# A change to a kernel

A Trainium2 kernel in Tile. Each change is traced through the code before it is run; then its result is given, and at the end why.

## The inputs

From the reference program:

~~~python
D_MODEL = 1024
BATCH = 1
SEQ = 256
DEPTH = 2
GRID_W = 64
CTX_LEN = 256
N_BRANCH = 3
MLA_HEADS = 8
MLA_Q_RANK = 384
MLA_KV_RANK = 256
MLA_NOPE = 64
MLA_ROPE = 32
MLA_V = 64
DIFF_HEADS = 4
DIFF_QK = 64
DIFF_V = 128
RET_HEADS = 4
RET_K = 64
RET_V = 128
RET_CHUNK = 128
BRANCH_W = 512
D_FF = 2816
N_MOD = 9
ROPE_BASE = 10000.0
Q_BLOCK = 128
EPS = 1e-6
PROJ_SIZES = (MLA_Q_RANK, MLA_KV_RANK, MLA_ROPE,
              DIFF_HEADS * 2 * DIFF_QK, DIFF_HEADS * 2 * DIFF_QK, DIFF_HEADS * DIFF_V,
              RET_HEADS * RET_K, RET_HEADS * RET_K, RET_HEADS * RET_V, RET_HEADS * RET_V,
              N_BRANCH * D_MODEL)
PROJ_DIM = sum(PROJ_SIZES)
kernel_name = 'hybrid_mla_diff_retention_trunk'
_drawn_inputs = setup_inputs
def setup_inputs(seed: int = 0) -> dict:
    key = jax.random.key(seed)
    ks = jax.random.split(key, 26)
    f32 = jnp.float32
    d, nl = D_MODEL, DEPTH
    def nrm(i, shape, scale):
        return jax.random.normal(ks[i], shape, f32) * scale
    def gain(i, shape):
        return 1.0 + 0.02 * jax.random.normal(ks[i], shape, f32)
    base_decay = jnp.log(-jnp.log1p(-jnp.exp2(-5.0 - jnp.arange(RET_HEADS, dtype=f32))))
    return {
        'x': nrm(0, (BATCH, SEQ, d), 1.0),
        'c': nrm(1, (BATCH, d), 1.0),
        'ctx': nrm(2, (BATCH, CTX_LEN, d), 1.0),
        'c_ctx': nrm(3, (d,), 1.0),
        'ada_w': nrm(4, (nl, d, N_MOD * d), 0.5 * d ** -0.5),
        'ada_b': nrm(5, (nl, N_MOD * d), 0.02),
        'norm_gain': gain(6, (nl, 3, d)),
        'ffn1_w1': nrm(7, (nl, d, D_FF), d ** -0.5),
        'ffn1_w3': nrm(8, (nl, d, D_FF), d ** -0.5),
        'ffn1_w2': nrm(9, (nl, D_FF, d), D_FF ** -0.5),
        'ffn2_w1': nrm(10, (nl, d, D_FF), d ** -0.5),
        'ffn2_w3': nrm(11, (nl, d, D_FF), d ** -0.5),
        'ffn2_w2': nrm(12, (nl, D_FF, d), D_FF ** -0.5),
        'w_in': nrm(13, (nl, d, PROJ_DIM), d ** -0.5),
        'mla_q_norm': gain(14, (nl, MLA_Q_RANK)),
        'mla_w_qb': nrm(15, (nl, MLA_Q_RANK, MLA_HEADS * (MLA_NOPE + MLA_ROPE)), MLA_Q_RANK ** -0.5),
        'mla_kv_norm': gain(16, (nl, MLA_KV_RANK)),
        'mla_w_kvb': nrm(17, (nl, MLA_KV_RANK, MLA_HEADS * (MLA_NOPE + MLA_V)), MLA_KV_RANK ** -0.5),
        'diff_lambda': nrm(18, (nl, 4, DIFF_QK), 0.1),
        'diff_norm': gain(19, (nl, DIFF_V)),
        'ret_decay': base_decay + 0.05 * jax.random.normal(ks[20], (nl, 2, RET_HEADS), f32),
        'ret_norm': gain(21, (nl, RET_V)),
        'w_branch': nrm(22, (nl, N_BRANCH, BRANCH_W, d), BRANCH_W ** -0.5),
        'w_out': nrm(23, (nl, d, d), d ** -0.5),
        'final_norm': gain(24, (d,)),
    }
def setup_inputs(seed=0):
    import zlib
    import numpy as np
    out = dict(_drawn_inputs(seed))
    spreads = {}
    factors = {'norm_gain': 5.802,
     'mla_q_norm': 8.0,
     'mla_kv_norm': 8.0,
     'diff_norm': 54.358,
     'ret_norm': 8.0,
     'final_norm': 8.084}
    for name, (base, spread) in spreads.items():
        noise = np.random.default_rng([zlib.crc32(name.encode()), seed]).standard_normal(out[name].shape)
        drawn = base * np.exp(spread * noise) if base else spread * noise
        out[name] = jnp.asarray(drawn.astype(out[name].dtype))
    for name, factor in factors.items():
        out[name] = (out[name] * factor).astype(out[name].dtype)
    return out
~~~

## The kernel

This version passes the check below. Parts that the changes do not touch are left out, as marked.

~~~python
import heapq
import math
from collections import deque
from contextlib import ExitStack, nullcontext
import numpy as np
import concourse.bacc as bacc
import concourse.bass as bass
import concourse.tile as tile
from concourse import bass_utils, mybir
F32 = mybir.dt.float32
F32R = mybir.dt.float32r
BF16 = mybir.dt.bfloat16
AF = mybir.ActivationFunctionType
ALU = mybir.AluOpType
AX = mybir.AxisListType
ET = mybir.EngineType
D = 1024
KD = 8
SEQ = 256
CTX = 256
T = SEQ + CTX
DEPTH = 2
DFF = 2816
NFF = DFF // 128
FF_GROUPS = ((0, 8), (8, 15), (15, 22))
NMOD = 9
EPS = 1e-6
STRASSEN = ((1, 0),)
ST_GROUPS = ((0, 6), (6, 12), (12, 16), (16, 22))
GRID_W = 64
ROPE_BASE = 10000.0
RET_ORDER = [*range(0, 16), *range(32, 48), *range(16, 32), *range(48, 64)]
BW = 512
MLA_SCALE = 96 ** -0.5
GAP_DIFF = (1200, 1500)
GAP_RET = 6000
GAP_MLA = 2600
SLACK_DIFF = 2500
SLACK_MLA = 1500
LAG = (1500, 3000)
WARMTH = (5, 6, 7)
STEP = 700
WARM = 8
PIECE = 256
HOLD = 4
EST = 1.2
DEEP = (2, 2, 2)
AT = (1, 3)
KEEP = (2, 1, 1, 4, 2, 4, 2)
HOOK = (2.2, 0.9)
ALL = slice(0, 128)
HX = slice(0, SEQ)
HC = slice(SEQ, T)
SM_GAIN = 0
SM_ADAB = 24
SM_QN = SM_ADAB + 72
SM_KVN = SM_QN + 3
SM_DN = SM_KVN + 2
SM_RN = SM_DN + 1
SM_DEC = SM_RN + 1
SM_LAM = SM_DEC + 8
SM_FIN = SM_LAM + 256
SM_W = SM_FIN + 8
FM_DIFF_Q, FM_DIFF_K, FM_RET_Q, FM_RET_K, FM_RET_G, FM_P0, FM_P1, FM_GATE = 0, 4, 8, 10, 12, 16, 19, 21
N_FM = 45
CB_ID = 0
CB_SEL = 128
CB_DC, CB_DS, CB_RC, CB_RS, CB_MC, CB_MS = (136 + 256 * i for i in range(6))
CB_POS = 136 + 256 * 6
CB_W = CB_POS + 8
class Builder:
    TAGS = {"sq": ("a", 2, T), "mod": ("a", 2, T), "silu": ("b", 2, T), "th": ("b", 2, T), "on": ("b", 2, T),
            "gg": ("c", 3, T), "PT": ("c", 3, T), "junk": ("c", 3, T), "P": ("p", 4, T), "acc": ("acc", 2, T), "tail": ("b", 2, T), "s1": ("a", 2, T), "sw": ("a", 2, T), "sv": ("kc", 1, T), "su": ("b", 2, T),
            "kctx": ("kc", 1, T), "krope": ("kc", 1, T), "diag": ("diag", 2, 128), "zr": ("d", 2, SEQ),
            "kd": ("d", 2, SEQ), "rt": ("e", 2, SEQ), "state": ("e", 2, SEQ),
            "lamj": ("diag", 2, 128)}
    def __init__(self, ctx, tc, a):
        self.tc, self.nc, self.a = tc, tc.nc, a
        mk = lambda name, bufs, **kw: ctx.enter_context(tc.tile_pool(name=name, bufs=bufs, **kw))
# ... lines 80 to 87 left out
        self.ps_mm = mk("ps_mm", 3, space=bass.MemoryType.PSUM)
        self.ps_s = mk("ps_s", 2, space=bass.MemoryType.PSUM)
        self.ps_t = mk("ps_t", 2, space=bass.MemoryType.PSUM)
        self.ps_o = mk("ps_o", 1, space=bass.MemoryType.PSUM)
        self.dp = mk("dp", 2, space=bass.MemoryType.DRAM)
        self.clock = {"pe": 0.0, "dve": 0.0, "act": 0.0}
        self.events = []
        self.seq = 0
        self.busy = False
        self.fillq = deque()
        self.adaq = iter(())
        self.owed = 0.0
    def tick(self, ns):
        self.clock["pe"] += ns
        if self.busy:
            return
        while self.events and self.events[0][0] <= self.clock["pe"]:
            self.fire()
    def fire(self):
        t, _, fn = heapq.heappop(self.events)
        self.clock["pe"] = max(self.clock["pe"], t)
        self.busy = True
        fn()
        self.busy = False
    def at(self, t, fn):
        heapq.heappush(self.events, (max(t, self.clock["pe"]), self.seq, fn))
        self.seq += 1
    def est(self, eng, ns, after):
        self.clock[eng] = max(self.clock[eng], after) + ns * EST + 60
        return self.clock[eng]
    def fill_step(self):
        while self.fillq:
            if next(self.fillq[0], self) is self:
                self.fillq.popleft()
            else:
                return True
        return False
    def advance(self):
        if self.events and self.events[0][0] <= self.clock["pe"]:
            self.fire()
        elif not self.fill_step():
            if not self.events:
                return False
            self.fire()
        return True
    def until(self, cond):
        while not cond():
            if not self.advance():
                raise RuntimeError("nothing left to do")
    def until_t(self, t):
        while self.clock["pe"] < t:
            if not (self.events and self.events[0][0] <= t) and not self.fillq:
                self.clock["pe"] = t
                return
            self.advance()
    def drain(self, fills=False):
        while self.events or (fills and self.fillq):
            self.advance()
    def gap(self, ns):
        t = self.clock["pe"] + ns
        while self.clock["pe"] < t and self.fill_step():
            pass
    def pair(self, name, dt=F32R, pool=None):
        return (pool or self.qkv).tile([128, 2, T], dt, tag="pair", name=name)
    def mm_bank(self):
        return self.ps_mm.tile([128, T], F32, tag="mm", name="mm")
    def s_bank(self):
        return self.ps_s.tile([128, T], F32, tag="s", name="s")
    def t_bank(self):
        return self.ps_t.tile([128, T], F32, tag="t", name="t")
    def o_bank(self):
        return self.ps_o.tile([128, T], F32, tag="o", name="o")
    def tmp(self, name, dt=F32):
        tag, bufs, w = self.TAGS[name]
        return self.tp.tile([128, w * (2 if dt == BF16 else 1)], dt, tag=tag, name=name, bufs=bufs)
    def small(self, w, tag, bufs=3):
        return self.sp.tile([128, w], F32, tag=tag, name=tag, bufs=bufs)
    def unit(self, src, n=1024, big=False, pool=False):
        nc = self.nc
        raw = self.rawp.tile([128, 1024], F32, tag="raw", name="raw")
        nc.sync.dma_start(raw[:, :n], src)
        if big:
            hi, lo = (self.qkv.tile([128, 1024], F32R, tag="pair", name="wx") for _ in range(2))
        else:
            hi, lo = (self.wp.tile([128, 1024], F32R, tag=g, name=g) for g in ("whi", "wlo"))
# ... lines 173 to 179 left out
    def mm(self, out, lhsT, rhs, start=True, stop=True, **kw):
        self.nc.tensor.matmul(out, lhsT=lhsT, rhs=rhs, start=start, stop=stop, **kw)
        return max(214.0, out.shape[-1] * 1.67)
    def mm3(self, out, sh, sl, mh, ml, start, stop, **kw):
        nc = self.nc
        nc.tensor.matmul(out, lhsT=sl, rhs=mh, start=start, stop=False, **kw)
        nc.tensor.matmul(out, lhsT=sh, rhs=ml, start=False, stop=False, **kw)
        nc.tensor.matmul(out, lhsT=sh, rhs=mh, start=False, stop=stop, **kw)
        return 3 * max(107.0, out.shape[-1] * 0.422)
    def gemm(self, out, w, acts, cols, m=128, off=0):
        hi, lo = w
        nk = len(acts)
        c = 0.0
        for k, p in enumerate(acts):
            ws = slice(off + k * m, off + (k + 1) * m)
            c += self.mm3(out[:, cols], hi[:, ws], lo[:, ws], p[:, 0, cols], p[:, 1, cols], k == 0, k == nk - 1)
            if k % 2 == 1 or k == nk - 1:
                self.tick(c)
                c = 0.0
                yield
    def run(self, g):
        for _ in g:
            pass
    def consts(self):
        nc, a, cp = self.nc, self.a, self.cp
        cb = cp.tile([128, CB_W], F32, name="cb")
        self.cb = cb
        self.ident = cb[:, CB_ID:CB_ID + 128]
        self.ones = cp.tile([128, 128], F32, name="ones")
        nc.vector.memset(self.ones, 1.0)
        nc.scalar.activation(self.small(1, "lut", 1), self.ones[:, 0:1], AF.Silu)
        self.ct = cp.tile([128, KD, 2], F32, name="ct")
        nc.scalar.dma_start(self.ct, a["ct"])
        self.sm = [cp.tile([128, SM_W], F32, name=f"sm{l}") for l in range(DEPTH)]
        self.neghalf = cp.tile([128, 4], F32, name="neghalf")
        nc.gpsimd.memset(self.neghalf, -0.5)
        self.mods = [cp.tile([128, 2, NMOD, KD], F32, name=f"mods{l}") for l in range(DEPTH)]
        self.gs = [cp.tile([128, 2, 3, KD], F32, name=f"gs{l}") for l in range(DEPTH)]
    def load_x(self):
        self.xT = []
        for k in range(KD):
            t = self.xp.tile([128, T], F32, tag="x", name="x")
            self.nc.sync.dma_start(t, self.a["xc"][k])
            self.xT.append(t)
        self.nc.sync.dma_start(self.cb[:, 0:CB_DC], self.a["consts"][:, 0:CB_DC])
        self.nc.sync.dma_start(self.sm[0], self.a["smalls"][0])
    def late_consts(self):
        nc, a = self.nc, self.a
        nc.sync.dma_start(self.cb[:, CB_DC:], a["consts"][:, CB_DC:])
        for l in range(1, DEPTH):
            nc.sync.dma_start(self.sm[l], a["smalls"][l])
    def cond(self, queue):
        nc = self.nc
        out = []
        for s in range(2):
            t = self.qkv.tile([128, 1024], F32, tag="pair", name="cond")
            queue.dma_start(t, self.a["cvec"][s].to_broadcast([128, 1024]))
            nc.scalar.activation(t, t, AF.Silu)
            out.append(t)
        return out
    def ada_dot(self, l, m, k, raw, cond, streams):
        junk = self.tmp("junk", BF16)
        for s in streams:
            self.nc.vector.scalar_tensor_tensor(out=junk, in0=raw, scalar=1.0, in1=cond[s], op0=ALU.mult, op1=ALU.mult,
                                                accum_out=self.mods[l][:, s, m, k:k + 1])
    def ada(self, l, mods, cond):
        nc, a = self.nc, self.a
        M, sm = self.mods[l], self.sm[l]
        self.araw = [self.qkv.tile([128, 1024], F32, tag="pair", name="araw") for _ in range(2)]
        for m in mods:
            ns = (0,) if l == DEPTH - 1 and m > 4 else (0, 1)
            for k in range(KD):
                raw = self.araw[k % 2]
                nc.sync.dma_start(raw, a["ada"][l, m, k])
                self.ada_dot(l, m, k, raw, cond, ns)
                if k < KD - 1:
                    yield len(ns)
            for s in ns:
                d = M[:, s, m, :]
                nc.vector.tensor_tensor(out=d, in0=d, in1=sm[:, SM_ADAB + m * KD:SM_ADAB + (m + 1) * KD], op=ALU.add)
                if m in (1, 4, 7):
                    j = m // 3
                    nc.vector.scalar_tensor_tensor(out=self.gs[l][:, s, j, :], in0=d, scalar=1.0,
                                                   in1=sm[:, SM_GAIN + j * KD:SM_GAIN + (j + 1) * KD],
                                                   op0=ALU.add, op1=ALU.mult)
                elif m in (2, 5, 8):
                    nc.vector.tensor_scalar_mul(d, d, 0.5)
            yield len(ns)
    def hook(self, n):
        self.owed += 2 * n
        while self.owed > 0:
            d = next(self.adaq, None)
            if d is None:
                self.owed = 0.0
                return
            self.owed -= d
    def sumsq(self, acc, chunk, cols, first, tail=None):
        nc = self.nc
        if tail is not None:
            nc.scalar.activation(tail[:, cols], chunk[:, cols], AF.Square)
        elif first:
            nc.scalar.activation(acc[:, cols], chunk[:, cols], AF.Square)
        else:
            sq = self.tmp("sq")
            nc.scalar.activation(sq[:, cols], chunk[:, cols], AF.Square)
            nc.vector.tensor_tensor(out=acc[:, cols], in0=acc[:, cols], in1=sq[:, cols], op=ALU.add)
    def rstd(self, sums, n, scale, tag):
        nc = self.nc
        ms = self.small(4, "ms")
        nc.vector.tensor_scalar(out=ms[:, :n], in0=sums, scalar1=scale, scalar2=EPS, op0=ALU.mult, op1=ALU.add)
        r = self.small(4, tag)
        nc.gpsimd.tensor_tensor(out=r[:, :n], in0=ms[:, :n], in1=self.neghalf[:, :n], op=ALU.pow)
        return r
    def spread(self, R, r, n):
        c = 0.0
        for b in range(n):
            c += self.mm(R[:, b * 128:(b + 1) * 128], r[:, b:b + 1].to_broadcast([128, 128]), self.ident)
        return c
    def norm_chain(self, acc, nfeat, cols, apply, lag=1300, tail=None, warm=None):
        nc = self.nc
        n = (cols.stop - cols.start) // 128
        def busy(i):
            if warm:
                o = self.o_bank()
                for _ in range(warm[i]):
                    self.mm(o[:, 0:128], self.ones, self.ident)
# ... lines 306 to 320 left out
        def bcast(r):
            R = self.t_bank()
            self.tick(self.spread(R, r, n))
            busy(2)
            apply(R)
        self.at(self.clock["pe"] + lag, sums)
    def modulate(self, out, chunk, R, gs, sh, cols, keep=None):
        nc = self.nc
        n = cols.stop - cols.start
# ... lines 330 to 340 left out
    def split(self, out, src, cols):
        nc = self.nc
        hi, lo = out[:, 0, cols], out[:, 1, cols]
        nc.scalar.copy(hi, src[:, cols])
        nc.vector.tensor_tensor(out=lo, in0=src[:, cols], in1=hi.bitcast(F32), op=ALU.subtract)
    def start_norm(self, l, j, acc, s, cols, tail, stash=False):
        if s == 0:
            self.hn = [self.pair("h", pool=self.hp) for _ in range(KD)]
            self.hready = [0, 0]
            self.stash = [self.pair("stash", F32) for _ in range(KD // 2)] if stash else None
        def apply(R):
            def one(k):
                self.modulate(self.hn[k], self.xT[k], R, self.gs[l][:, s, j, k:k + 1],
                              self.mods[l][:, s, 3 * j, k:k + 1], cols,
                              self.stash[k // 2][:, k % 2, cols] if stash else None)
                self.hready[s] = k + 1
                if k + 1 < KD:
                    self.at(self.clock["pe"] + STEP, lambda: one(k + 1))
            one(0)
        self.norm_chain(acc, D, cols, apply, LAG[s], tail, WARMTH if (l, j) == (DEPTH - 1, 2) else None)
    def out_phase(self, getw, acts, l, gm, halves, acc, after, pre, each=None, begin=0):
        nc = self.nc
        cols = slice(halves[0][1].start, halves[-1][1].stop)
        ns = 3 if len(halves) == 2 and after else 0
        tail = self.tmp("tail") if acc is not None else None
        def evac(c, ps, s, hc):
            nc.vector.scalar_tensor_tensor(out=self.xT[c][:, hc], in0=ps[:, hc], scalar=self.mods[l][:, s, gm, c:c + 1],
                                           in1=self.xT[c][:, hc], op0=ALU.mult, op1=ALU.add)
            if acc is not None:
                self.sumsq(acc, self.xT[c], hc, c == 0, tail if c == KD - 1 else None)
            if each is not None:
                each(c)
# ... lines 373 to 406 left out
    def first_units(self, srcs):
        got = []
        def pre(i):
            if i == 0:
                got.extend(self.unit(x, big=True) for x in srcs[:2])
            else:
                got.extend(self.unit(x) for x in srcs[2:])
        return got, pre
    def ff_evac(self, pa, pb, cols):
        nc = self.nc
        t = self.tmp("silu")
        nc.scalar.activation(t[:, cols], pa[:, cols], AF.Silu)
        gg = self.tmp("gg")
        nc.vector.tensor_tensor(out=gg[:, cols], in0=t[:, cols], in1=pb[:, cols], op=ALU.mult)
        gt = self.pair("g")
        self.split(gt, gg, cols)
        return gt
    def ff_units(self, l, i):
        return [self.a["w13"][l, i, f, j] for f in range(2) for j in range(2)]
    def token_forms(self, l, j):
        nc = self.nc
        M = self.mods[l]
        X, C = M[:, 0, 3 * j, :], M[:, 1, 3 * j, :]
# ... lines 430 to 433 left out
        add = nc.vector.scalar_tensor_tensor
        at = lambda k, cols: self.stash[k // 2][:, k % 2, cols]
        def cut(out, q, cols, sign):
            src = self.stash[q][:, :, cols]
            hi, lo = (out[:, i, :].rearrange("p (k t) -> p k t", k=2) for i in range(2))
            nc.scalar.activation(hi, src, AF.Copy, scale=sign)
            add(out=lo, in0=src, scalar=sign, in1=hi.bitcast(F32), op0=ALU.mult, op1=ALU.subtract)
# ... lines 441 to 452 left out
        def third():
            for q in range(2):
                cut(n3[q], q, HC, 1.0)
        def fourth():
            for k in range(4):
                add(out=at(k, HX), in0=at(k, HX), scalar=X[:, k + 4:k + 5], in1=at(k + 4, HX),
                    op0=ALU.add, op1=ALU.add)
            for q in range(2):
                cut(n4[q], q, HX, -1.0)
        h = self.hn
        plain = lambda k0, cols: [(h[k0 + k][:, 0, cols], h[k0 + k][:, 1, cols]) for k in range(4)]
        form = lambda t: [tuple(t[k // 2][:, i, (k % 2) * SEQ:(k % 2 + 1) * SEQ] for i in range(2)) for k in range(4)]
        return {"b11": plain(0, HX), "b21": plain(4, HX), "b22": plain(4, HC), "n1": plain(0, HC),
                "n2": form(n2), "n3": form(n3), "n4": form(n4)}, third, fourth
    def product(self, out, w, acts, start, stop):
        hi, lo = w
        for j in range(2):
            o = out[:, j * SEQ:(j + 1) * SEQ]
            c = 0.0
            for k, (mh, ml) in enumerate(acts):
                ws = slice(j * 512 + k * 128, j * 512 + (k + 1) * 128)
                c += self.mm3(o, hi[:, ws], lo[:, ws], mh, ml, start and j + k == 0, k == 3, skip_group_check=True)
            self.clock["pe"] += c
    def ff_sevens(self, l, i, banks, halves, gm):
        nc, a, j = self.nc, self.a, STRASSEN.index((l, i))
        W = a["w13p"][j]
        npair = NFF // 2
        add = nc.vector.tensor_tensor
        neg = nc.vector.scalar_tensor_tensor
        width = lambda gi: 128 * (ST_GROUPS[gi][1] - ST_GROUPS[gi][0])
        steps, loads = [], []
        after = {f1 // 2 - 1: gi for gi, (f0, f1) in enumerate(ST_GROUPS[:-1])}
        steps.append((1, "p1"))
        for p in range(1, npair):
            steps += [(p, k) for k in ("p2", "p6", "p5", "p7")]
            if p + 1 < npair:
                steps.append((p + 1, "p1"))
            steps += [(p, "p4"), (p, "p3")]
            if p in after:
                steps += [(after[p], c) for c in range(KD)]
        need = {"p1": "r0", "p2": "r1", "p6": "n", "p7": "s3", "p4": "r3"}
        for p, k in steps:
            if not isinstance(k, str):
                src = a["w2m"][j, k] if p == len(ST_GROUPS) - 2 else a["w2s"][j, p, k]
                loads.append(((p, k), src, None, width(p)))
            elif k in need:
                b = {"r0": (0, None), "r1": (1, None), "n": (2, 3), "s3": (0, 2), "r3": (3, None)}[need[k]]
                loads.append(((p, need[k]), W[p, b[0]], None if b[1] is None else W[p, b[1]], 1024))
        loads = deque(loads)
        free = deque(self.rawp.tile([128, 1024], F32, tag="raw", name="raw") for _ in range(4))
        extra = 4
        raws, forms, used = {}, {}, {-1, -2}
        state = {"nf": 0, "pre": -1, "extra": 4}
        def topup():
            while loads:
                if not free:
                    if not state["extra"]:
                        return
                    state["extra"] -= 1
                    free.append(self.qkv.tile([128, 1024], F32, tag="pair", name="raw"))
                key, src, plus, n = loads.popleft()
                raws[key] = b = free.popleft()
                nc.sync.dma_start(b[:, :n], src)
                if plus is not None:
                    nc.gpsimd.dma_start(b[:, :n], plus, accum_op=ALU.add)
        def release(key):
            free.append(raws.pop(key))
        def preadd(f):
            if f >= len(steps) or state["pre"] >= f:
                return
            state["pre"] = f
            p, k = steps[f]
            if k == "p6":
                add(out=raws[p, "r0"], in0=raws[p, "r0"], in1=raws[p, "n"], op=ALU.add)
            elif k == "p3":
                add(out=raws[p, "r1"], in0=raws[p, "r1"], in1=raws[p, "r0"], op=ALU.add)
                release((p, "r0"))
        def casts(most=4):
            new = []
            while len(used) < most and state["nf"] < len(steps):
                if new:
                    subs(new)
                    new = []
                f = state["nf"]
                state["nf"] += 1
                p, k = steps[f]
                preadd(f)
                key = (p, {"p1": "r0", "p2": "r1", "p6": "r0", "p5": "n", "p7": "s3", "p4": "r3", "p3": "r1"}.get(k, k))
                n = 1024 if isinstance(k, str) else width(p)
                hi, lo = (self.wp.tile([128, 1024], F32R, tag=g, name=g) for g in ("whi", "wlo"))
                nc.scalar.copy(hi[:, :n], raws[key][:, :n])
                forms[f] = hi, lo
                used.add(f)
                new.append((f, key, n))
            return new
        def subs(new):
            for f, key, n in new:
                hi, lo = forms[f]
                add(out=lo[:, :n], in0=raws[key][:, :n], in1=hi[:, :n].bitcast(F32), op=ALU.subtract)
                if steps[f][1] not in ("p1", "p2", "p6"):
                    release(key)
            preadd(state["nf"])
            topup()
        pend = [None]
        t = {}
        gts = []
        groups = [None] * len(ST_GROUPS)
        outs = {}
        topup()
        subs(casts())
        B, third, fourth = self.token_forms(l, 2 * i)
        used.clear()
        used.update((0, 1))
        gg = []
        for b in range(2):
            u = self.tmp("silu")
            nc.scalar.activation(u, banks[2 * b], AF.Silu)
            gg.append(self.tmp("gg"))
            add(out=gg[b], in0=u, in1=banks[2 * b + 1], op=ALU.mult)
            subs(casts(3 + b))
        gts += [self.pair("g") for _ in gg]
        def first_tiles():
            for g, v in zip(gts, gg):
                self.split(g, v, slice(0, T))
        between = {0: third, 1: fourth, 5: first_tiles}
        for f, (p, k) in enumerate(steps):
            act0 = dve0 = gate = None
            done = [f]
            w = forms.pop(f)
            if k == "p1":
                t[p] = d = {"q1": self.mm_bank()}
                self.product(d["q1"], w, B["b11"], True, False)
                d["s1"] = self.tmp("s1")
                act0 = lambda: nc.scalar.copy(d["s1"], d["q1"])
            elif k == "p2":
                d = t[p]
                d["g"] = [self.pair("g") for _ in range(2)]
# ... lines 590 to 593 left out
                gate = d["s1"], d["g"][0], HX, False
            elif k == "p6":
                d = t[p]
                self.product(d["q1"], w, B["n2"], False, False)
# ... lines 598 to 629 left out
            else:
# ... lines 631 to 637 left out
                def evac(c):
                    for s, hc in halves:
                        neg(out=self.xT[c][:, hc], in0=outs[c][:, hc], scalar=self.mods[l][:, s, gm, c:c + 1],
                            in1=self.xT[c][:, hc], op0=ALU.mult, op1=ALU.add)
                if k == 0:
                    run(0, w, range(ng - 2))
                    w0, done = w, []
                elif k == 1:
                    run(1, w, range(ng - 2))
                    run(0, w0, range(ng - 2, ng))
# ... lines 648 to 661 left out
            if gate:
                u, v = gate[0][:, 0:SEQ], gate[0][:, SEQ:T]
                hi, lo = gate[1][:, 0, gate[2]], gate[1][:, 1, gate[2]]
                silu = lambda: nc.scalar.activation(u, u, AF.Silu)
                mul = lambda: add(out=u, in0=u, in1=v, op=ALU.mult)
            if gate and gate[3]:
                silu()
            new = casts()
            if gate and not gate[3]:
                silu()
            if gate and gate[3]:
                mul()
            subs(new)
            if gate and not gate[3]:
                mul()
            if gate:
                nc.scalar.copy(hi, u)
                pend[0] = lambda lo=lo, u=u, hi=hi: add(out=lo, in0=u, in1=hi.bitcast(F32), op=ALU.subtract)
            if f in between:
                between[f]()
        if pend[0]:
            pend[0]()
        return gts
    def gated(self, f, gt, cols):
        nc = self.nc
        u, v = f[:, 0:SEQ], f[:, SEQ:T]
        nc.scalar.activation(u, u, AF.Silu)
        nc.vector.tensor_tensor(out=u, in0=u, in1=v, op=ALU.mult)
        hi, lo = gt[:, 0, cols], gt[:, 1, cols]
        nc.scalar.copy(hi, u)
        nc.vector.tensor_tensor(out=lo, in0=u, in1=hi.bitcast(F32), op=ALU.subtract)
    def ffn(self, l, i, halves, first, acc, after, pre, begun=None, each=None):
        nc, a = self.nc, self.a
        cols = slice(halves[0][1].start, halves[-1][1].stop)
        gm = 2 if i == 0 else 8
        start = []
        if begun is None:
            banks = [self.mm_bank(), self.s_bank(), self.mm_bank(), self.s_bank()]
            for s, hc in halves:
                h = self.hn
                for k in range(KD):
# ... lines 703 to 708 left out
                    self.tick(c)
            if (l, i) not in STRASSEN:
                start = [self.ff_evac(banks[2 * f], banks[2 * f + 1], cols) for f in range(2)]
            self.hook(3)
        else:
            start = begun
        if (l, i) in STRASSEN:
            with self.tc.manual_schedule(engines={ET.DVE, ET.Activation, ET.SP, ET.Pool}):
                gts = self.ff_sevens(l, i, banks, halves, gm)
            w2 = a["w2t"][STRASSEN.index((l, i))]
            self.out_phase(lambda c: self.unit(w2[c], 768), gts, l, gm, halves, acc, after, pre, each, 2)
            return
        h = self.hn
        for gi, (f0, f1) in enumerate(FF_GROUPS):
            gts = start
            start = []
            for f in range(f0 + len(gts), f1):
                with self.tc.issue_after(self.last_act) if gi == 0 and f < HOLD and begun is None else nullcontext():
                    wa = self.unit(a["w13"][l, i, f, 0])
# ... lines 728 to 738 left out
    def startup(self):
        nc, a = self.nc, self.a
        l = 0
        M, sm = self.mods[0], self.sm[0]
# ... lines 743 to 749 left out
        def busy(n, w=128):
            for _ in range(n):
                self.mm(banks[0][:, 0:w], self.ones, wz[:, 0:w])
# ... lines 753 to 761 left out
        R = self.t_bank()
        self.hn = h = [self.pair("h", pool=self.hp) for _ in range(KD)]
        raws = {}
        def load(k):
            raw = [self.qkv.tile([128, 4, 256], F32, tag="pair", name="raw1") for _ in range(2)]
            for i in range(2):
                nc.sync.dma_start(raw[i], a["ada0"][k, i])
            raws[k] = raw, self.unit(a["wst"][k], 768, pool=True)
        def rows(k, keep=0):
            for j in range(KD):
                if j == 4:
                    busy(keep)
                g = slice(32 * (j % 4), 32 * (j % 4) + 32)
                nc.tensor.matmul(mp[g, 0:256], lhsT=cw[:, j, :], rhs=raws[k][0][j // 4][:, j % 4, :], start=j < 4,
                                 stop=j >= 4)
            t = self.tmp("zr")
            nc.scalar.copy(t, mp[:, 0:256])
            return t
        def cols(k, t):
            o = mp[:, 256 + 4 * k:260 + 4 * k].rearrange("p (m c) -> p m c", m=2)
            for m in range(2):
                self.mm(o[:, m, :], t[:, m * 128:(m + 1) * 128], self.cb[:, CB_SEL:CB_SEL + 2])
            for m in range(2):
                nc.vector.tensor_scalar(out=M[:, :, m, k], in0=o[:, m, :], scalar1=sm[:, SM_ADAB + m * KD + k:SM_ADAB + m * KD + k + 1],
                                        scalar2=None, op0=ALU.add)
            nc.vector.tensor_scalar(out=self.gs[0][:, :, 0, k], in0=M[:, :, 1, k], scalar1=1.0,
                                    scalar2=sm[:, SM_GAIN + k:SM_GAIN + k + 1], op0=ALU.add, op1=ALU.mult)
# ... lines 789 to 814 left out
        cond = self.cond(nc.sync)
        self.adaq = self.ada(0, range(2, NMOD), cond)
        return [self.ff_evac(banks[2 * f], banks[2 * f + 1], slice(0, T)) for f in range(3)]
    def ret_tables(self, l):
        nc = self.nc
        sm = self.sm[l]
        lg = self.sp.tile([128, 8], F32, tag="lg", name="lg", bufs=1)
        nc.scalar.activation(lg, sm[:, SM_DEC:SM_DEC + 8], AF.Exp)
        nc.vector.tensor_scalar_mul(lg, lg, -1.0)
        dec = self.sp.tile([128, 4, 4, 2], F32, tag="dec", name="dec", bufs=1)
# ... lines 825 to 833 left out
    def ret_masks(self):
        nc, a = self.nc, self.a
        M = [self.pair("mask", F32) for _ in range(2)]
        rf, rb = (self.rawp.tile([128, 1024], F32, tag="raw", name="rel") for _ in range(2))
# ... lines 838 to 866 left out
    def rope(self, dst, ps, r, half, cos, sin, ncols, scale=1.0):
        nc = self.nc
        z = self.tmp("zr")
        nc.scalar.activation(z[r], ps[r, HX], AF.Copy, scale=scale)
        if ncols > SEQ:
            nc.scalar.activation(dst[r, HC], ps[r, HC], AF.Copy, scale=scale)
        t = self.tmp("rt")
        nc.vector.stream_shuffle(out=t[r], in_=z[r], mask=[i ^ half for i in range(32)])
        nc.vector.tensor_tensor(out=t[r], in0=t[r], in1=self.cb[r, sin:sin + SEQ], op=ALU.mult)
        nc.vector.tensor_tensor(out=z[r], in0=z[r], in1=self.cb[r, cos:cos + SEQ], op=ALU.mult)
        nc.vector.tensor_tensor(out=dst[r, HX], in0=z[r], in1=t[r], op=ALU.add)
    def fm_proj(self, l, u, h, ncols):
        w = self.unit(self.a["win"][l, u])
        ps = self.mm_bank()
        yield from self.gemm(ps, w, h, slice(0, ncols))
        return ps
    def v_proj(self, l, j, h, halves, first=None):
        nc = self.nc
        out = [self.pair("v", F32) for _ in range(2)]
# ... lines 886 to 912 left out
    def diff_proj(self, l, h, nq):
        self.dqk = []
        for hd in range(4):
            qk = self.pair("dqk", F32)
            for i, (base, n) in enumerate(((FM_DIFF_Q, nq), (FM_DIFF_K, T))):
                ps = yield from self.fm_proj(l, base + hd, h, n)
                self.rope(qk[:, i, :], ps, ALL, 16, CB_DC, CB_DS, n)
            self.dqk.append(qk)
# ... lines 921 to 924 left out
        def kctx(qk, c):
            def go():
                tk = self.t_bank()
                for b in range(2):
                    nc.tensor.transpose(tk[:, b * 128:(b + 1) * 128], qk[:, 1, SEQ + b * 128:SEQ + (b + 1) * 128],
                                        self.ident)
                self.tick(214)
                kv = self.kctx.rearrange("p (b f) -> p b f", b=2)[:, :, c * 128:(c + 1) * 128]
                nc.scalar.copy(kv, tk[:, 0:256].rearrange("p (b f) -> p b f", b=2))
            return go
# ... lines 935 to 951 left out
    def score_banks(self, w):
        if w == SEQ:
            b = self.s_bank()
            return [b[:, 0:SEQ], b[:, SEQ:T]], b
        return [self.s_bank(), self.s_bank()], None
    def score_wait(self, w, slack):
        n = 1 if w == SEQ else 2
        self.until_t(max(self.sfree[:n]) - slack)
        self.sfree = self.sfree[n:]
    def softmax(self, S, both, w, P, s):
        nc = self.nc
        nm = self.small(2, "nm", 4)
# ... lines 964 to 991 left out
    def back(self, src, nqb):
        nc = self.nc
        yt = self.t_bank()
        for b in range(nqb):
            nc.tensor.transpose(yt[:, b * 128:(b + 1) * 128], src[:, b * 128:(b + 1) * 128], self.ident)
        self.tick(nqb * 118)
        return yt
    def row_norm(self, on, ss, nqb):
        nc = self.nc
        r = self.rstd(ss[:, :nqb], nqb, 1.0 / 128, "rr4")
        o3 = on[:, :nqb * 128].rearrange("p (q f) -> p q f", f=128)
        nc.vector.tensor_tensor(out=o3, in0=o3,
                                in1=r[:, :nqb].rearrange("p (q f) -> p q f", f=1).to_broadcast([128, nqb, 128]),
                                op=ALU.mult)
    def diff_attn(self, l, nqb, gap):
# ... lines 1007 to 1014 left out
        def prep(hd):
# ... lines 1016 to 1018 left out
            ks = [self.xp.tile([128, T], F32R, tag="x", name="ks") for _ in range(4)]
# ... lines 1020 to 1030 left out
        def unit(hd, qb, st):
# ... lines 1032 to 1035 left out
            S = [self.s_bank()[:, :w] for _ in range(2)]
            P = [self.tmp("P"), self.tmp("P")]
# ... lines 1038 to 1052 left out
            def tr():
                pt, t = self.transp(P[0], nk, 0)
                left[0] -= 1
                self.at(t, lambda: pv(pt))
# ... lines 1057 to 1077 left out
            def fin(on):
                w = nqb * 128
                yt = self.back(on, nqb)
                yp = self.pair("y")
                hi, lo = yp[:, 0, :w], yp[:, 1, :w]
                nc.scalar.activation(hi, yt[:, :w], AF.Copy, scale=self.pgain[:, 0:1])
                nc.vector.scalar_tensor_tensor(out=lo, in0=yt[:, :w], scalar=self.pgain[:, 0:1], in1=hi.bitcast(F32),
                                               op0=ALU.mult, op1=ALU.subtract)
                y[hd] = yp
# ... lines 1087 to 1104 left out
    def ret_attn(self, l, nqb, gap):
# ... lines 1106 to 1109 left out
        def unit(hd):
# ... lines 1111 to 1115 left out
            A = []
# ... lines 1117 to 1122 left out
            for st in range(nqb // 2):
                t0 = st * SEQ
                S = self.s_bank()
# ... lines 1126 to 1175 left out
            def fin(on):
                yt = self.back(on, nqb)
                yf = self.tmp("gg")
                nc.vector.scalar_tensor_tensor(out=yf[:, :w], in0=yt[:, :w], scalar=self.pgain[:, 1:2],
                                               in1=self.rg[c][:, hd % 2, :w], op0=ALU.mult, op1=ALU.mult)
                yp = self.pair("y")
                self.split(yp, yf, slice(0, w))
                y[hd] = yp
                left[0] -= 1
# ... lines 1185 to 1194 left out
        nc, sm = self.nc, self.sm[l]
        acc = self.tmp("acc")
        raws = []
# ... lines 1198 to 1205 left out
        def apply(R):
            pn = [self.pair("pn") for _ in raws]
            for i, z in enumerate(raws):
                self.modulate(pn[i], z, R, sm[:, gcol + i:gcol + i + 1], None, slice(0, n))
            self.pn[j] = pn
        self.norm_chain(acc, 128 * nch, slice(0, n), apply, 2500)
    def mla_p1(self, l, h, nq):
        yield from self.mla_norm(l, h, 0, FM_P1, T, 2, SM_KVN)
    def mla_p0(self, l, h, nq):
        yield from self.mla_norm(l, h, 1, FM_P0, nq, 3, SM_QN)
        w = self.unit(self.a["wkr"][l], 768)
        ps = self.mm_bank()
        yield from self.gemm(ps[0:96, :], w, h, slice(0, T), m=96)
        self.krope = kr = self.tmp("krope")
        self.rope(kr, ps, slice(64, 96), 8, CB_MC, CB_MS, T)
# ... lines 1221 to 1223 left out
        p1 = self.pn[0]
# ... lines 1225 to 1237 left out
    def mla_rope(self, l, nq):
        self.qrope = self.pair("qrope", F32)
        for c in range(2):
            w = self.unit(self.a["wqr"][l, c], 384)
            ps = self.mm_bank()
            yield from self.gemm(ps, w, self.pn[1], slice(0, nq))
            self.rope(self.qrope[:, c, :], ps, ALL, 8, CB_MC, CB_MS, nq, MLA_SCALE)
# ... lines 1245 to 1262 left out
        def done():
            self.mqk[pr] = qk
        self.at(self.clock["pe"] + 2500, done)
    def mla_attn(self, l, h, nq, nqb, gap):
# ... lines 1267 to 1270 left out
        def unit(pr, qb, st):
# ... lines 1272 to 1276 left out
            P = [self.tmp("P"), self.tmp("P")]
# ... lines 1278 to 1291 left out
            def tr():
                pts = []
                for i in range(2):
                    pt, t = self.transp(P[i], nk, 1 - i)
                    pts.append(pt)
                left[0] -= 1
                self.at(t, lambda: pv(pts))
# ... lines 1299 to 1336 left out
    def gate(self, l, u, h, nq, out):
        w = self.unit(self.a["win"][l, FM_GATE + u])
        pg = self.mm_bank()
        yield from self.gemm(pg, w, h, slice(0, nq))
        self.nc.scalar.activation(out, pg[:, 0:nq], AF.Tanh, scale=0.5)
    def gates(self, l, br, h, nq, cs):
        for c in cs:
            if c % 2 == 0:
                self.th.append(self.pair("gate", F32))
            yield from self.gate(l, br * KD + c, h, nq, self.th[c // 2][:, c % 2, 0:nq])
    def merge(self, l, br, y, h, nq, first):
        nc, a = self.nc, self.a
        cols = slice(0, nq)
        last = h is None
# ... lines 1351 to 1354 left out
        for c in range(KD):
# ... lines 1356 to 1364 left out
            if first:
                self.acc[c] = self.xp.tile([128, T], F32, tag="x", name="acc")
# ... lines 1367 to 1377 left out
    def mixer(self, l, nq, first, spill, acc, after, pre):
        nc, a = self.nc, self.a
        nqb = nq // 128
        halves = ((0, HX), (1, HC))
        self.dv = self.v_proj(l, 0, None, halves, first)
        h = self.hn
        for k in range(KD):
            nc.gpsimd.dma_start(spill[k][:, 0:nq], self.xT[k][:, 0:nq])
        with self.tc.issue_after(self.last_act):
            self.lam(l, 0.8 - 0.6 * math.exp(-0.3 * l))
        self.run(self.diff_proj(l, h, nq))
        self.rv = self.v_proj(l, 1, h, ((None, slice(0, T)),))
        self.drain()
        with self.tc.issue_after(self.last_act):
            self.ret_tables(l)
        self.pn = [None, None]
        self.fillq.append(self.ret_proj(l, h, nq))
        self.fillq.append(self.mla_p1(l, h, nq))
        ydiff = self.diff_attn(l, nqb, GAP_DIFF[l])
        self.fillq.append(self.merge(l, 1, ydiff, h, nq, True))
        self.until(lambda: len(self.fillq) <= 1)
        self.drain()
        yret = self.ret_attn(l, nqb, GAP_RET)
        self.fillq.append(self.merge(l, 2, yret, h, nq, False))
        self.run(self.mla_p0(l, h, nq))
        self.until(lambda: self.pn[1] is not None)
        self.until(lambda: len(self.fillq) <= 1)
        self.mla_v(l)
        self.run(self.mla_rope(l, nq))
        self.mqk = {}
        self.run(self.mla_heads(l, nq, 0))
        self.drain(True)
        self.th = []
        ymla = self.mla_attn(l, h, nq, nqb, GAP_MLA)
        self.drain(True)
        self.run(self.merge(l, 0, ymla, None, nq, False))
        self.xT = []
        for k in range(KD):
            t = self.xp.tile([128, T], F32, tag="x", name="x")
            nc.gpsimd.dma_start(t[:, 0:nq], spill[k][:, 0:nq])
            self.xT.append(t)
        self.out_phase(lambda c: self.unit(a["wout"][l, c]), self.hacc, l, 5, halves if nq == T else halves[:1],
                       acc, after, pre)
    def turn_out(self, c):
        nc = self.nc
        if c % 4 == 0:
            self.ot = [self.s_bank() if c else self.t_bank() for b in range(2)]
            self.outs = getattr(self, "outs", []) + [self.ot]
        xg = self.tmp("zr")
        nc.vector.tensor_scalar_mul(xg, self.xT[c][:, HX], self.sm[0][:, SM_FIN + c:SM_FIN + c + 1])
        def go(ot=self.ot):
            for b in range(2):
                nc.tensor.transpose(ot[b][:, (c % 4) * 128:(c % 4 + 1) * 128], xg[:, b * 128:(b + 1) * 128], self.ident)
            self.tick(236)
        self.at(self.clock["pe"] + (3400 if c < KD - 1 else 1200), go)
    def finish(self, acc, tail):
        nc = self.nc
        st = self.o_bank()
        for b in range(2):
            ts = slice(b * 128, (b + 1) * 128)
            self.mm(st[:, b:b + 1], acc[:, ts], self.ones[:, 0:1], True, False)
            self.mm(st[:, b:b + 1], tail[:, ts], self.ones[:, 0:1], False, True)
        r = self.rstd(st[:, :2], 2, 1.0 / D, "rstd")
        self.drain()
        for b in range(2):
            o = self.qkv.tile([128, D], F32, tag="pair", name="fin")
# ... lines 1444 to 1447 left out
    def build(self):
        nc, a = self.nc, self.a
        both = ((0, HX), (1, HC))
        self.consts()
        self.load_x()
        begun = self.startup()
        self.late_consts()
        spills = [self.dp.tile([KD, 128, T], F32, name=f"spill{l}", tag=f"spill{l}", bufs=1) for l in range(DEPTH)]
        first = None
        for l in range(DEPTH):
            last = l == DEPTH - 1
            halves = both[:1] if last else both
            acc = self.tmp("acc")
            nxt, pre = self.first_units([a["wv"][l, 0, u] for u in range(4)])
            self.ffn(l, 0, both, first, acc, lambda *v: self.start_norm(l, 1, acc, *v), pre, begun)
            begun = None
            self.run(self.adaq)
            acc2 = self.tmp("acc")
            first, pre = self.first_units(self.ff_units(l, 1))
            self.mixer(l, SEQ if last else T, nxt, spills[l], acc2,
                       lambda *v: self.start_norm(l, 2, acc2, *v), pre)
            if not last:
                self.adaq = self.ada(l + 1, range(NMOD), self.cond(nc.scalar))
            acc = self.tmp("acc")
            nxt, pre = (None, None) if last else self.first_units(self.ff_units(l + 1, 0))
            if last:
                self.ffn(l, 1, halves, first, acc, lambda s, hc, tail: self.finish(acc, tail), lambda i: None,
                         each=self.turn_out)
            else:
                self.ffn(l, 1, halves, first, acc, lambda *v: self.start_norm(l + 1, 0, acc, *v, stash=True), pre)
                first = nxt
def _consts():
    f = np.float32
    cb = np.zeros((128, CB_W), f)
    cb[:, CB_ID:CB_ID + 128] = np.eye(128, dtype=f)
# ... lines 1483 to 1486 left out
    def table(d, pos):
        inv = (f(ROPE_BASE) ** (-np.arange(0, d, 2, dtype=f) / f(d))).astype(f)
        ang = (pos.astype(f)[:, None] * inv[None, :]).astype(f)
        c, s = np.cos(ang).T, np.sin(ang).T
        return np.concatenate([c, c]), np.concatenate([-s, s])
# ... lines 1492 to 1516 left out
def _cols(w, n):
    k, m = w.shape[-2] // 128, w.shape[-1] // n
    lead = w.shape[:-2]
    w = w.reshape(lead + (k, 128, m, n))
    nl = len(lead)
    return np.ascontiguousarray(w.transpose(tuple(range(nl)) + (nl + 2, nl + 1, nl, nl + 3))).reshape(lead + (m, 128, k * n))
def _fm(v):
    return np.ascontiguousarray(np.swapaxes(v.reshape(v.shape[:-1] + (v.shape[-1] // 128, 128)), -1, -2))
def _layout(i):
    L = DEPTH
# ... lines 1527 to 1572 left out
    sm = []
# ... lines 1574 to 1583 left out
def kernel(**inputs):
# ... lines 1585 to 1588 left out
    for n, v in g.items():
        v = np.ascontiguousarray(v)
        arrays[f"in_{n}"] = v
        a[n] = nc.dram_tensor(f"in_{n}", v.shape, mybir.dt.from_np(v.dtype), kind="ExternalInput").ap()
    a["out"] = nc.dram_tensor("out_0", (2, 128, D), F32, kind="ExternalOutput").ap()
# ... lines 1594 to 1601 left out
~~~

## The check

Each version is built for the chip and then run in the instruction-level simulator with its race detector on. The run must end, and the outputs must be finite and agree with the reference within bounds. A version can fail by a data race, a semaphore race, a deadlock, NaN or inf, wrong values, a read of memory that it has not written, or a refusal by the build. The simulator fills memory that was never written with NaN and refuses most reads of bytes that still belong to an earlier tile. Tile gives a tile its slot at its first write; tiles of one tag take their slots in the order in which the code first writes them, while other ready work may be reordered; a deadlock over slots is found when the kernel is built.

## Change 1, to the kernel above

~~~diff
--- before.py
+++ after.py
@@ -25,7 +25,8 @@
 FF_GROUPS = ((0, 8), (8, 15), (15, 22))
 NMOD = 9
 EPS = 1e-6
-STRASSEN = ((1, 0),)
+STRASSEN = ((0, 1), (1, 0))
+DOTS = {(0, 1): ((0, 1, 2), ()), (1, 0): ((3, 4), (5, 6, 7))}
 ST_GROUPS = ((0, 6), (6, 12), (12, 16), (16, 22))
 GRID_W = 64
 ROPE_BASE = 10000.0
@@ -242,9 +243,43 @@
         for s in streams:
             self.nc.vector.scalar_tensor_tensor(out=junk, in0=raw, scalar=1.0, in1=cond[s], op0=ALU.mult, op1=ALU.mult,
                                                 accum_out=self.mods[l][:, s, m, k:k + 1])
+    def cond_halves(self, queue):
+        out = []
+        for s in range(2):
+            ts = [self.tmp("P") for _ in range(2)]
+            for i, t in enumerate(ts):
+                queue.dma_start(t, self.a["cvec"][s, :, i * T:(i + 1) * T].to_broadcast([128, T]))
+                self.nc.scalar.activation(t, t, AF.Silu)
+            out.append(ts)
+        return out
+    def half_dots(self, l, m, k, raw, streams):
+        M, nc = self.mods[l], self.nc
+        if k == 0:
+            self.second = self.small(2 * KD, "ah", 2)
+        for s in streams:
+            for i, o in ((0, M[:, s, m, k:k + 1]), (1, self.second[:, s * KD + k:s * KD + k + 1])):
+                junk = self.tmp("junk", BF16)
+                nc.vector.scalar_tensor_tensor(out=junk[:, :T], in0=raw[:, i * T:(i + 1) * T], scalar=1.0, in1=self.halves[s][i],
+                                               op0=ALU.mult, op1=ALU.mult, accum_out=o)
+        if k == KD - 1:
+            for s in streams:
+                d = M[:, s, m, :]
+                nc.vector.tensor_tensor(out=d, in0=d, in1=self.second[:, s * KD:(s + 1) * KD], op=ALU.add)
+            self.ada_end(l, m, streams)
+    def ada_end(self, l, m, ns):
+        nc, M, sm = self.nc, self.mods[l], self.sm[l]
+        for s in ns:
+            d = M[:, s, m, :]
+            nc.vector.tensor_tensor(out=d, in0=d, in1=sm[:, SM_ADAB + m * KD:SM_ADAB + (m + 1) * KD], op=ALU.add)
+            if m in (1, 4, 7):
+                j = m // 3
+                nc.vector.scalar_tensor_tensor(out=self.gs[l][:, s, j, :], in0=d, scalar=1.0,
+                                               in1=sm[:, SM_GAIN + j * KD:SM_GAIN + (j + 1) * KD],
+                                               op0=ALU.add, op1=ALU.mult)
+            elif m in (2, 5, 8):
+                nc.vector.tensor_scalar_mul(d, d, 0.5)
     def ada(self, l, mods, cond):
         nc, a = self.nc, self.a
-        M, sm = self.mods[l], self.sm[l]
         self.araw = [self.qkv.tile([128, 1024], F32, tag="pair", name="araw") for _ in range(2)]
         for m in mods:
             ns = (0,) if l == DEPTH - 1 and m > 4 else (0, 1)
@@ -254,16 +289,7 @@
                 self.ada_dot(l, m, k, raw, cond, ns)
                 if k < KD - 1:
                     yield len(ns)
-            for s in ns:
-                d = M[:, s, m, :]
-                nc.vector.tensor_tensor(out=d, in0=d, in1=sm[:, SM_ADAB + m * KD:SM_ADAB + (m + 1) * KD], op=ALU.add)
-                if m in (1, 4, 7):
-                    j = m // 3
-                    nc.vector.scalar_tensor_tensor(out=self.gs[l][:, s, j, :], in0=d, scalar=1.0,
-                                                   in1=sm[:, SM_GAIN + j * KD:SM_GAIN + (j + 1) * KD],
-                                                   op0=ALU.add, op1=ALU.mult)
-                elif m in (2, 5, 8):
-                    nc.vector.tensor_scalar_mul(d, d, 0.5)
+            self.ada_end(l, m, ns)
             yield len(ns)
     def hook(self, n):
         self.owed += 2 * n
@@ -498,7 +524,29 @@
             elif k in need:
                 b = {"r0": (0, None), "r1": (1, None), "n": (2, 3), "s3": (0, 2), "r3": (3, None)}[need[k]]
                 loads.append(((p, need[k]), W[p, b[0]], None if b[1] is None else W[p, b[1]], 1024))
+        plain = [deque(), deque()]
+        for m in DOTS[l, i][0]:
+            plain[0].extend((m, k, (0, 1)) for k in range(KD))
+        for m in DOTS[l, i][1]:
+            plain[1].extend((m, k, (0,)) for k in range(KD))
+        forms_at = [n for n, (p, k) in enumerate(steps) if not isinstance(k, str)]
+        pairs_at = [n for n, (p, k) in enumerate(steps) if k in ("p5", "p4") and p > 1]
+        where = {}
+        for at, q in ((forms_at, plain[0]), (pairs_at, plain[1])):
+            q = list(q)
+            for n, d in enumerate(q):
+                where[at[n * len(at) // len(q)]] = d
+        both, loads = loads, []
+        f = 0
+        for n, (p, k) in enumerate(steps):
+            if not isinstance(k, str) or k in need:
+                loads.append(both[f])
+                f += 1
+            if n in where:
+                loads.append((where[n], a["ada"][1, where[n][0], where[n][1]], None, 1024))
         loads = deque(loads)
+        waiting = deque(where[n] for n in sorted(where))
+        due = [0]
         free = deque(self.rawp.tile([128, 1024], F32, tag="raw", name="raw") for _ in range(4))
         extra = 4
         raws, forms, used = {}, {}, {-1, -2}
@@ -552,6 +600,12 @@
                 if steps[f][1] not in ("p1", "p2", "p6"):
                     release(key)
             preadd(state["nf"])
+            due[0] += sum(f in where for f, _, _ in new)
+            if due[0] and waiting[0] in raws:
+                due[0] -= 1
+                d = waiting.popleft()
+                self.half_dots(1, *d[:2], raws[d], d[2])
+                release(d)
             topup()
         pend = [None]
         t = {}
@@ -681,6 +735,11 @@
                 between[f]()
         if pend[0]:
             pend[0]()
+        while waiting:
+            d = waiting.popleft()
+            self.half_dots(1, *d[:2], raws[d], d[2])
+            release(d)
+            topup()
         return gts
     def gated(self, f, gt, cols):
         nc = self.nc
@@ -1465,9 +1524,11 @@
             acc2 = self.tmp("acc")
             first, pre = self.first_units(self.ff_units(l, 1))
             self.mixer(l, SEQ if last else T, nxt, spills[l], acc2,
-                       lambda *v: self.start_norm(l, 2, acc2, *v), pre)
-            if not last:
-                self.adaq = self.ada(l + 1, range(NMOD), self.cond(nc.scalar))
+                       lambda *v: self.start_norm(l, 2, acc2, *v, stash=not last), pre)
+            if last:
+                self.adaq = self.ada(l, (8,), self.cond(nc.scalar))
+            else:
+                self.halves = self.cond_halves(nc.scalar)
             acc = self.tmp("acc")
             nxt, pre = (None, None) if last else self.first_units(self.ff_units(l + 1, 0))
             if last:
~~~

### Trace

1. The diff, hunk by hunk.
 - `STRASSEN` gains `(0, 1)`, and `DOTS` names the modulation rows of layer 1 computed inside each `ff_sevens`.
 - `cond_halves` fills four `P` tiles [128, 512] by DMA and Silu.
 - `half_dots` writes `mods[l][:, s, m, k]` and column `s*8+k` of `self.second` (tag `ah`, 16 columns, 2 slots).
 - `ada_end` is the tail of `ada`, moved into a method.
 - `ff_sevens` builds `where` (step to dot) and mixes dot loads into `loads`, through the same raw buffers.
 - `subs` runs one due dot; a final loop runs the remainder.
 - `build` adds the stash after mixer 0, replaces the layer 1 `ada` by `cond_halves`, and runs `ada(1, (8,))` after mixer 1.

2. `STRASSEN` indices: does the host data follow? `W = a["w13p"][j]` uses `j = STRASSEN.index((l, i))`, so (0, 1) is 0 and (1, 0) is 1. The arrays come from `_layout`, whose lines are left out. No fault is drawn from them.

3. Stash for the new product: `token_forms(0, 2)` reads `self.stash` through `at`. `start_norm(0, 2, ..., stash=not last)` allocates 4 pairs for l = 0, and `apply` passes slices of them to `modulate`. The producer exists under that name. Whether the `pair` pool holds them beside the mixer's live tiles depends on a left-out pool size. This stays open, without evidence of a fault.

4. `cond_halves`: `cvec[s, :, i*T:(i+1)*T]` gives two 512-column pieces, and `raw[:, i*T:(i+1)*T]` matches them. Tag `P` has 4 slots, and 2 streams × 2 halves takes all four. Could attention displace them? Mixer 0 precedes the call, both `ff_sevens` calls use `halves`, and mixer 1 follows them. The visible `P` users are attention units. The lifetime closes.

5. Operand legality in `half_dots`: all inputs are fp32 in SBUF; `junk` is a BF16 tile of 1024 columns sliced to 512; `accum_out` is one fp32 column. The form equals that of `ada_dot`, at half width, with both inputs starting at partition 0. The split sum is completed by adding `second` at k = 7. For one row at a time the arithmetic is right.

6. Number of steps, by hand. `npair = 11`, so p runs 1..10. `after` maps f1//2-1 for the first three groups: 2, 5 and 7. Each adds `KD` = 8 integer steps. `forms_at` therefore has 24 entries.
 For (0, 1), rows 0, 1, 2 give 24 dots. The index `n*24//24` is n, so each dot gets its own step. Every column k = 0..7 of rows 0, 1, 2 is written, both streams. These are the rows that the norm and `gm = 2` of `ffn(1, 0)` read. This part is sound.

7. For (1, 0), rows 3 and 4 give 16 dots over 24 form steps. The index `n*24//16` is 0, 1, 3, 4, 6, ..., 22, all distinct. Nothing is lost there.
 Rows 5, 6, 7 give 24 dots over `pairs_at`, defined by `k in ("p5", "p4") and p > 1`. p is 2..10, nine values, and two steps each give 18 entries.

8. Does `where[at[n * len(at) // len(q)]] = d` keep 24 dots on 18 positions? The index is `n*18//24`: n = 0 gives 0, n = 1 gives 0, n = 2 gives 1, n = 3 gives 2, n = 4 gives 3, n = 5 gives 3, n = 8 and 9 give 6, and n = 22 and 23 give 16 and 17. The assignment overwrites its key. So n = 0, 4, 8, 12, 16, 20 are replaced by n+1.
 With 8 dots per row these are k = 0 and k = 4 of rows 5, 6 and 7. Six dots vanish from `where`; `loads` and `waiting` are both formed from `where`, so no later line restores them. The final `while waiting` sees only survivors.

9. Who else writes `mods[1][:, 0, 5, 0]`? The old `ada(1, range(NMOD))` did; it is removed. The new `ada(1, (8,))` touches row 8 only. `startup` writes `self.mods[0]`. `consts` creates the `mods` tiles and the printed part has no memset. These bytes have no writer before the next step.

10. First reader: the dot (5, 7, (0,)) survives, being n = 7 at index 5. It enters `k == KD - 1`, where `d = M[:, 0, 5, :]` covers all 8 columns, and `tensor_tensor(out=d, in0=d, in1=self.second[...])` reads columns 0 and 4. No `accum_out` has written them. The simulator holds NaN there, so this is a read of memory never written. It happens inside the second `ff_sevens`, on every schedule. Rows 6 and 7 repeat it, and mixer 1's output phase would use the row 5 result.

11. A second fault: `self.second` is one attribute for two interleaved queues. Since (5, 0) is lost, `if k == 0` never allocates a tile for row 5. Its partial sums land in the tile of whichever of rows 3 and 4 is current, in columns 0..7 of stream 0. Row 3 or 4 can then add a partial sum belonging to row 5. That is wrong data without any unwritten read, and later in rank.

12. Raw buffers: can dot loads starve the weights? Loads are queued in step order with eight buffers. About five weight pieces are held at once (`r0`, `r1`, `n`, `s3`, `r3`, with the next `r0` overlapping). A dot is released in `subs`, followed by `topup`. `due` never exceeds the waiting dots, so `waiting[0]` exists whenever it is tested. No cycle shows.

13. `ada_end` keeps the removed block's operations and order, on the same engine. Row 8 is left to the hooks of `ffn(1, 1)`, some of them left out; nothing there precedes step 10.

14. Weighing: the lost dots are certain and independent of timing. They leave columns of `mods[1]` unwritten that `ada_end`'s caller reads. The mixed `second` ranks behind them, and the open space question behind both. The forecast is a read of never-written SBUF in the (1, 0) product, which would otherwise spread as NaN.

Verdict before the run: it reads memory that it has not written, or goes out of bounds (chance of passing: 3 in 100).

### Result

The version read memory that it had not written, or went out of bounds.

~~~text
RuntimeError: Attempt to read data for sbuf tensor mods1_107 (id: 14) accessed memory that's partially uninitialized
~~~

## Trying a fix

Steps 8 to 10 found this fault. `mods1_107` is `self.mods[1]`, partially written because `where` keeps 18 of the 24 dots of rows 5, 6 and 7. The repair needs a distinct step for every dot; one row order also closes the shared `self.second` of step 11.

~~~diff
--- before.py
+++ after.py
@@ -525,16 +525,7 @@
                 b = {"r0": (0, None), "r1": (1, None), "n": (2, 3), "s3": (0, 2), "r3": (3, None)}[need[k]]
                 loads.append(((p, need[k]), W[p, b[0]], None if b[1] is None else W[p, b[1]], 1024))
-        plain = [deque(), deque()]
-        for m in DOTS[l, i][0]:
-            plain[0].extend((m, k, (0, 1)) for k in range(KD))
-        for m in DOTS[l, i][1]:
-            plain[1].extend((m, k, (0,)) for k in range(KD))
-        forms_at = [n for n, (p, k) in enumerate(steps) if not isinstance(k, str)]
-        pairs_at = [n for n, (p, k) in enumerate(steps) if k in ("p5", "p4") and p > 1]
-        where = {}
-        for at, q in ((forms_at, plain[0]), (pairs_at, plain[1])):
-            q = list(q)
-            for n, d in enumerate(q):
-                where[at[n * len(at) // len(q)]] = d
+        plain = [(m, k, s) for ms, s in zip(DOTS[l, i], ((0, 1), (0,))) for m in ms for k in range(KD)]
+        at = [n for n, (p, k) in enumerate(steps) if not isinstance(k, str) or (k in ("p5", "p4") and p > 1)]
+        where = {at[n * len(at) // len(plain)]: d for n, d in enumerate(plain)}
         both, loads = loads, []
         f = 0
~~~

The 24 form steps and 18 pair steps give 42 places for 40 dots, or for 24, so no key repeats and rows finish one after another. At most four weight pieces and about one dot hold the eight buffers when a load is needed, so `raws` should contain it. Dots still start after `first_tiles`. The main remaining risk is row 8, whose hooks in `ffn(1, 1)` are partly left out, and value bounds. Chance of passing: 85 in 100.

The patched version passed the check.

The run confirms that the patched placing builds, runs and agrees with the reference; it was not run on a chip. The patch cures the fault: every dot gets its own step. Running rows in one sequence also removes the mixing in `self.second`, which no run tested alone. It gives up the two separate placements: dots of rows 0 to 4 now also fall on pair steps, but none is dropped.

## Why change 1 failed

The deciding rule comes from the code: a dictionary key keeps one value, so a scaled index loses items once it has fewer positions than items. Before the change the nested loops of `ada` issued each dot directly, with no key in between.

A chip would be harmed too (not run): columns 0 and 4 of rows 5, 6 and 7 would be built on whatever SBUF held, not on their dots.

The trace in hindsight. Steps 7 to 10 decided it, and the arithmetic recounts correctly. Step 11 is false in "Its partial sums land in the tile of whichever of rows 3 and 4 is current". (2, p5) and (2, p4) precede the first form step, so k = 1 and k = 2 of row 5 land in the tile left by row 2; only k = 3, 5, 6 and 7 go to row 3's tile. Row 3 adds second halves of row 5 (k = 3 and 5) and also of row 6 (k = 1 and 2). "Row 3 or 4 can then add a partial sum belonging to row 5" is false for row 4: row 5 is finished before row 4 has a tile. Row 4 takes in nothing of row 6 either, because its own dots k = 3 to 7 come after row 6 is finished and overwrite the columns that row 6 wrote there. Step 11's "without any unwritten read" is false too: dot (6, 7) reads column 4 of row 4's tile, which has no writer by then, because k = 4 of row 6 is lost and k = 4 of row 4 comes later. The mixing itself is real, and the patched version lacks it because each row finishes before the next one takes its tile. Steps 2 and 3 rested on left-out lines; the passing run settles for this check that the host arrays and the stash space suffice. It also shows that the buffers of step 12 do not deadlock with the patched placing, and that the hooks of step 13 leave no harmful gap in row 8.

To carry over. When a change spreads work items over steps through a dictionary keyed by a scaled index, count the positions against the items: fewer positions silently drop items, and each dropped item's output then has no writer unless other code writes it.
